# A change to a kernel

A Trainium2 kernel in raw Bass. Each change is traced through the code before it is run; then its result is given, and at the end why.

## The inputs

From the reference program:

~~~python
D_MODEL = 2048
BATCH = 1
SEQ = 128
DEPTH = 1
DEC_BATCH = 1
DEC_SEQ = 512
PAST_LEN = 128
GRID_W = 64
N_HEADS = 12
HEAD_DIM = 128
D_ATTN = N_HEADS * HEAD_DIM
D_SSM = 512
SSM_GROUP = 16
N_GROUPS = D_SSM // SSM_GROUP
STATE_DIM = 64
D_MIX = D_ATTN + D_SSM
D_IN = 3 * D_ATTN + D_SSM
WIN_H = 8
WIN_W = 16
Q_COL_BLOCK = 16
K_COL_BLOCK = 32
N_COL_BLOCKS = GRID_W // Q_COL_BLOCK
CTX_Q_BLOCK = 128
N_EXPERTS = 16
EXPERT_FF = 1024
CAPACITY_FACTOR = 2
EPS = 1e-6
NEG_INF = -1e30
kernel_name = "hymba_natten_s5_ec_diffusion_step"
~~~

The reference program's inputs, by name, type and shape:

~~~text
x_prompt: float32 [1, 128, 2048]
x_sample: float32 [1, 512, 2048]
cache_k: float32 [1, 1, 128, 12, 128]
cache_v: float32 [1, 1, 128, 12, 128]
state_ssm_re: float32 [1, 1, 2, 32, 64]
state_ssm_im: float32 [1, 1, 2, 32, 64]
c: float32 [1, 2048]
c_ctx: float32 [2048]
w_ada: float32 [1, 2048, 12288]
b_ada: float32 [1, 12288]
norm1_g: float32 [1, 2048]
norm2_g: float32 [1, 2048]
w_in: float32 [1, 2048, 5120]
q_norm_g: float32 [1, 128]
k_norm_g: float32 [1, 128]
rel_pos_bias: float32 [1, 12, 15, 31]
ssm_a_re: float32 [1, 2, 32, 64]
ssm_a_im: float32 [1, 2, 32, 64]
ssm_log_dt: float32 [1, 2, 32]
ssm_b_re: float32 [1, 2, 32, 64, 16]
ssm_b_im: float32 [1, 2, 32, 64, 16]
ssm_c_re: float32 [1, 2, 32, 16, 64]
ssm_c_im: float32 [1, 2, 32, 16, 64]
ssm_d: float32 [1, 512]
w_glu: float32 [1, 512, 512]
b_glu: float32 [1, 512]
w_out: float32 [1, 2048, 2048]
w_router: float32 [1, 2048, 16]
w_expert_gate: float32 [1, 16, 2048, 1024]
w_expert_up: float32 [1, 16, 2048, 1024]
w_expert_down: float32 [1, 16, 1024, 2048]
~~~

## The kernel

This version passes the check below. Parts that the changes do not touch are left out, as marked.

~~~python
from contextlib import ExitStack, contextmanager
import math
import numpy as np
import concourse.bass as bass
from concourse import mybir
F32 = mybir.dt.float32
U32 = mybir.dt.uint32
ALU = mybir.AluOpType
ACT = mybir.ActivationFunctionType
AX = mybir.AxisListType.X
P = 128
D = 2048
KT = D // P
N_CTX = 128
N_LAT = 512
TOK = N_CTX + N_LAT
TT = TOK // P
GRID_W = 64
ROWS = N_LAT // GRID_W
HEADS = 12
HD = 128
D_ATTN = HEADS * HD
D_SSM = 512
STATE = 64
SSM_C = 16
MIX_T = (D_ATTN + D_SSM) // P
CHUNKS_M = D_SSM // P
QS = 4
EXPERTS = 16
FF = 1024
CAP_L = 2 * N_LAT // EXPERTS
CAP_C = 2 * N_CTX // EXPERTS
SLOTS = CAP_L + CAP_C
EPS = 1e-6
NEG = -1e30
RPB_W = 31
RPB_H = 15
SPAN = 7 * RPB_W + 32 + 16
RPB_PAD = 16
SEG = 32
NSEG = N_LAT // SEG
BANK = 512
ADA_MIX = 2 * D // BANK
assert ADA_MIX // 2 == TT - 1, "a tile of x after every two pieces"
ADA_LATE = 4 * D // (8 * CHUNKS_M)
KEY_START = [0, 64, 192, 256]
VARIANT = [0, 1, 1, 2]
BIAS_OFF = [16, 8, 0]
START = 12
class Chain:
    def __init__(self, eng, sem):
        self.eng, self.sem, self.base, self.k = eng, sem, 0, 0
    def mark(self, ins):
        ins.then_inc(self.sem, 1)
        self.k += 1
    def wait(self):
        self.eng.wait_ge(self.sem, self.base + self.k)
    def link(self, ins):
        self.mark(ins)
        self.wait()
    @contextmanager
    def body(self, i, per):
        start, self.base, self.k = self.base + self.k, self.base + self.k + i * per, 0
        yield
        assert self.k == per, (self.k, per)
        self.base, self.k = start, 0
    def passed(self, n):
        self.base = self.base + n
def trunk_step(nc, t, out):
    ctx = ExitStack()
    with ctx:
        def sb(name, shape, dt=F32):
            return ctx.enter_context(nc.sbuf_tensor(name, shape, dt))
        free = []
        def sem(name):
            return ctx.enter_context(nc.semaphore(name))
        def free_sem(name, start=START):
            s = sem(name)
            free.append((s, start))
            return s
        def apart(eng):
            eng.sem_inc(s_steps, 1)
        mod_d = nc.dram_tensor("mod_rows", (2, 6 * D), F32, kind="Internal").ap()
        h2_d = nc.dram_tensor("h2_rows", (TOK, D), F32, kind="Internal").ap()
        PS = ctx.enter_context(nc.psum_tensor("PS", [P, 8 * BANK], F32))
        def bank(b, n=BANK, at=0):
            return PS[:, b * BANK + at:b * BANK + at + n]
        consts = sb("consts", [P, 352])
        ident, ones = consts[:, 0:128], consts[:, 128:256]
        masks = consts[:, 256:352].rearrange("p (v k) -> p v k", v=3)
        hT_ = sb("hT_", [P, KT * TOK])
# ... lines 92 to 108 left out
        work = sb("work", [P, 31880])
        used = [0]
        def at(start):
            used[0] = start
        def take(n, parts=P):
            a = used[0]
            used[0] += n
            assert used[0] <= 31880, used[0]
            return work[0:parts, a:a + n]
# ... lines 118 to 120 left out
        BT = take(2048).rearrange("p (m d c l) -> p m (d c l)", m=4, d=2, c=2)
        CT = take(3072).rearrange("p (m d c l) -> p m d c l", m=4, d=2, c=3)
# ... lines 123 to 202 left out
        ssq = take(TT * 4).rearrange("p (t n) -> p t n", t=TT)
        slot_gate = take(16, SLOTS)
        slot_row = take(16, SLOTS).bitcast(U32)
        row_now = [take(1, SLOTS).bitcast(U32) for _ in range(2)]
        at(0)
        RING = 3
        w_ring = [take(8192) for _ in range(RING)]
        gate2 = mixT_[0:SLOTS, 0:D]
        xs = [mixT_[0:SLOTS, D * (1 + i):D * (2 + i)] for i in range(2)]
        y_e = [mixT_[0:SLOTS, D * (3 + i):D * (4 + i)] for i in range(2)]
        xsT = [hT_[:, i * 1280:(i + 1) * 1280].rearrange("p (k s) -> p k s", k=KT) for i in range(2)]
        act_g = hT_[:, 2560:2560 + 8 * SLOTS]
        actT = hT_[:, 4608:4608 + 8 * SLOTS].rearrange("p (k s) -> p k s", k=8)
        s_eps = sem("s_eps")
        s_xsum = sem("s_xsum")
        s_root = free_sem("s_root")
# ... lines 219 to 310 left out
        s_x1out = sem("s_x1out")
# ... lines 312 to 321 left out
        s_slot = sem("s_slot")
        s_gate2 = sem("s_gate2")
        s_w = [sem(f"s_w{i}") for i in range(RING)]
        s_row = sem("s_row")
        s_gath = [sem(f"s_gath{i}") for i in range(2)]
        s_xsT = sem("s_xsT")
        s_xsev = sem("s_xsev")
        s_gu = free_sem("s_gu")
        s_sg = sem("s_sg")
        s_hh = free_sem("s_hh")
        s_dn = free_sem("s_dn")
        s_ye = free_sem("s_ye")
        s_scat = sem("s_scat")
        s_added = free_sem("s_added")
# ... lines 336 to 345 left out
        y_out, new_k, new_v, st_re, st_im = (out[n] for n in ("y", "new_k", "new_v", "st_re", "st_im"))
        w_in_v = t["w_in"].rearrange("(k p) n -> p k n", p=P)
        w_ada_v = t["w_ada"].rearrange("(k p) n -> p k n", p=P)
        w_out_v = t["w_out"].rearrange("(k p) n -> p k n", p=P)
        w_gate_v = t["w_gate"].rearrange("e (k p) n -> p e k n", p=P)
        w_up_v = t["w_up"].rearrange("e (k p) n -> p e k n", p=P)
        w_down_v = t["w_down"].rearrange("e (k p) n -> p e k n", p=P)
        def windows(a):
            if a == 4:
                return [(64, TT - 1, 0, P)]
            first = KEY_START[a]
            if first % P == 0:
                local = [(64, first // P, 0, P), (64 + P, first // P + 1, 0, P)]
            else:
                return [(0, first // P, 64, P), (P, first // P + 1, 0, P), (64 + 256, None, 0, P),
                        (2 * P, first // P + 2, 0, 64)]
            return local + [(64 + 256, None, 0, P)]
        def more_heads(g):
            return not isinstance(g, int) or g < HEADS - 1
        def heads_in_turn(eng, step):
            step(0, 0, 0, None)
            with eng.Fori(0, HEADS // 2 - 1) as i:
                step(2 * i + 1, 1, i, 2 * i)
                step(2 * i + 2, 0, i + 1, 2 * i + 1)
            step(HEADS - 1, 1, HEADS // 2 - 1, HEADS - 2)
            step(None, 0, None, HEADS - 1)
        block = ctx.enter_context(nc.Block())
        @block.sync
        def _(sp):
# ... lines 375 to 377 left out
            with sp.Fori(0, ADA_MIX // 2) as i:
                for s in range(2):
# ... lines 380 to 383 left out
                    apart(sp)
                    sp.dma_start(w_ada_ring[s], w_ada_v[:, :, bass.ds(n * BANK, BANK)]).then_inc(s_ada[s], 16)
                    sp.dma_start(b_ada_ring[s], t["b_ada"][:, bass.ds(n * BANK, BANK)].to_broadcast([2, BANK]))\
                        .then_inc(s_ada[s], 16)
# ... lines 388 to 407 left out
            def head_weights(h, s):
                for j in range(3):
                    sp.dma_start(w_qkv[s][:, :, j, :], w_in_v[:, :, bass.ds(h * P + j * D_ATTN, P)])\
                        .then_inc(s_wqkv[s], 16)
            def head_cache(h, s):
                sp.dma_start(kc_in[s], t["cache_k"][:, bass.ds(h * P, P)]).then_inc(s_cache[s], 16)
                sp.dma_start(vc[s], t["cache_v"][:, bass.ds(h * P, P)]).then_inc(s_cache[s], 16)
# ... lines 415 to 420 left out
            for qc in range(16):
                src = bass.AP(t["rpb"].tensor, qc, [[RPB_W, 8], [RPB_W * RPB_H, HEADS], [1, SPAN]])
                sp.dma_start(spans[qc * 8:(qc + 1) * 8, :, :], src).then_inc(s_span, 16)
            head_weights(1, 1)
            head_cache(1, 1)
# ... lines 426 to 441 left out
            for n in range(4):
                s = n % 2
                if n >= 2:
                    sp.wait_ge(s_omm, START + 5 * (n - 1))
                sp.dma_start(w_out_ring[s], w_out_v[:, :, n * BANK:(n + 1) * BANK]).then_inc(s_wout[s], 16)
                if n == 0:
                    sp.dma_start(x1, t["x"].rearrange("(t p) d -> p t d", p=P)).then_inc(s_xre, 16)
                if n >= 2:
                    sp.wait_ge(s_x1, START + 5 * (n - 1))
                for c in range(2):
                    sp.dma_start(gate1[s][:, c, :], mod_d[1 - c:2 - c, 2 * D + n * BANK:2 * D + (n + 1) * BANK]
                                 .to_broadcast([P, BANK])).then_inc(s_g1[s], 16)
            sp.wait_ge(s_pv, START + 5 * HEADS)
            sp.wait_ge(s_o, START + 5 * HEADS)
# ... lines 456 to 460 left out
                        .then_inc(s_n2load, 16)
            sp.dma_start(norm2, t["norm2"].to_broadcast([P, D])).then_inc(s_n2load, 16)
            sp.dma_start(w_r, t["w_router"].rearrange("(k p) e -> p k e", p=P)).then_inc(s_n2load, 16)
            def piece(e, j):
                dst = w_ring[j % RING].rearrange("p (u k n) -> p u k n", u=2, k=4)
                for u in range(2):
                    if j < 4:
                        src = (w_gate_v, w_up_v)[u][:, bass.ds(e, 1), 4 * j:4 * j + 4, :]
                    else:
                        src = w_down_v[:, bass.ds(e, 1), 4 * u:4 * u + 4, (j - 4) * 1024:(j - 3) * 1024]
                    sp.dma_start(dst[:, u], src.rearrange("p e k n -> p (e k) n")).then_inc(s_w[j % RING], 16)
            def rest_of_expert(e):
                sp.wait_ge(s_dn, START + 4 * e)
                apart(sp)
                piece(e, 2)
                for j in range(3, 6):
                    sp.wait_ge(s_gu, START + 4 * e + j - 2)
                    apart(sp)
                    piece(e, j)
            sp.wait_ge(s_omm, START + 5 * 4)
            piece(0, 0)
            piece(0, 1)
            sp.wait_ge(s_x1, START + 5 * 4)
            sp.wait_ge(s_h2, TT)
            with sp.Fori(0, EXPERTS - 1) as e:
                rest_of_expert(e)
                for j in range(2):
                    if j == 0:
                        sp.wait_ge(s_gu, START + 4 * e + 4)
                    else:
                        sp.wait_ge(s_dn, START + 4 * e + 2)
                    apart(sp)
                    piece(e + 1, j)
            rest_of_expert(EXPERTS - 1)
            sp.wait_ge(s_scat, 16 * EXPERTS)
        @block.scalar
        def _(act):
# ... lines 498 to 502 left out
            for dst, name in ((r_are, "a_re"), (r_aim, "a_im"), (r_h0r, "h0_re"), (r_h0i, "h0_im")):
                act.dma_start(dst, t[name]).then_inc(s_rows, 16)
            act.wait_ge(s_bzero, 2)
            for c, name in enumerate(("b_re", "b_im")):
                v = bexp[:, c, :].rearrange("p (t g e) -> p t g e", t=32, g=2)
                for g in range(2):
                    src = t[name].rearrange("(r g) p c -> g p r c", g=2)[g]
                    act.dma_start(v[64 * g:64 * g + 64, :, g, :], src).then_inc(s_bload, 16)
            for c, name in enumerate(("c_re", "c_im")):
                v = cexp[:, c, :].rearrange("p (t l) -> p t l", t=8)
                for q in range(QS):
                    for g in range(2):
                        src = t[name].rearrange("(m q g) c p -> q g c m p", q=QS, g=2)[q, g]
                        row = 32 * q + 16 * g
                        act.dma_start(v[row:row + 16, :, 64 * g:64 * g + 64], src).then_inc(s_cload, 16)
            act.wait_ge(s_pt, 1)
            act.wait_ge(s_pcol, 1)
# ... lines 520 to 527 left out
            def x_sums(i):
                act.wait_ge(s_x, 16 * (i + 1))
                act.wait_ge(s_xt, START + 4 * i)
                act.activation(x_n, x_in, ACT.Square, accum_out=small[:, 0:1]).then_inc(s_xsum, 1)
                act.wait_ge(s_xsum, i + 1)
                act.wait_ge(s_eps, 1)
                act.activation(small[:, 1:2], small[:, 0:1], ACT.Sqrt, bias=eps[:, :], scale=1 / D).then_inc(s_xss, 1)
            def x_turned(i):
                for b in range(4):
                    act.wait_ge(s_xt, START + 4 * i + b + 1)
                    act.activation(hT[:, 4 * b:4 * b + 4, bass.ds(i * P, P)], bank(4 + b).rearrange("p (k t) -> p k t", k=4),
                                   ACT.Copy).then_inc(s_xev, 1)
# ... lines 540 to 567 left out
            def context_phases(m, j):
                act.wait_ge(s_table, 8 * m + j + 1)
                act.activation(rot[j % 3][:, :, N_LAT:TOK], rot[j % 3][:, :, 0:N_CTX], ACT.Copy).then_inc(s_rot, 1)
# ... lines 571 to 639 left out
            def root(h, which):
                act.wait_ge(s_ss, START + 2 * h + which + 1)
                act.activation(rstd, bank(4, TOK), ACT.Sqrt, bias=eps[:, :], scale=1 / HD).then_inc(s_root, 1)
            def step(h, s, pair, g):
# ... lines 644 to 671 left out
                act.wait_ge(s_knev, START + h + 1)
                act.dma_start(new_k[:, bass.ds(h * P, P)], knat[s]).then_inc(s_kvout[s], 16)
                act.wait_ge(s_vmm, START + 2 * h + 2)
                act.activation(vS[s][:, 4, :], bank(2 * s + 1, P), ACT.Copy).then_inc(s_vev, 1)
                act.wait_ge(s_vev, START + 2 * h + 2)
                act.dma_start(new_v[:, bass.ds(h * P, P)], vS[s][:, 4, :]).then_inc(s_kvout[s], 16)
                slot(g, gs, 6)
            act.wait_ge(s_padz, 1)
            heads_in_turn(act, step)
            with act.Fori(0, 2) as i:
                for s in range(2):
                    n = 2 * i + s
                    for tt in range(TT):
                        act.wait_ge(s_x1, START + 5 * n + tt + 1)
                        act.wait_ge(s_ss2, START + 5 * n + tt)
                        act.activation(junk, x1[:, tt, bass.ds(n * BANK, BANK)], ACT.Square,
                                       accum_out=ssq[:, tt, bass.ds(n, 1)]).then_inc(s_ss2, 1)
            for tt in range(TT):
                act.wait_ge(s_ssum, tt + 1)
                act.activation(stat[:, tt, 5:6], stat[:, tt, 0:1], ACT.Sqrt, bias=eps[:, :], scale=1 / D).then_inc(s_nroot, 1)
            for tt in range(TT):
                act.wait_ge(s_h2, tt + 1)
                act.dma_start(y_out[tt * P:(tt + 1) * P, :], x1[:, tt, :]).then_inc(s_x1out, 16)
                act.dma_start(h2_d[tt * P:(tt + 1) * P, :], h2[tt % 2]).then_inc(s_h2out[tt % 2], 16)
                for b in range(4):
                    act.wait_ge(s_h2T, 4 * tt + b + 1)
# ... lines 698 to 705 left out
            act.wait_ge(s_h2out[1], 32)
            act.wait_ge(s_logit, TT)
            act.dma_start(gate2[0:CAP_L, :], mod_d[1:2, 5 * D:6 * D].to_broadcast([CAP_L, D])).then_inc(s_gate2, 16)
            act.dma_start(gate2[CAP_L:SLOTS, :], mod_d[0:1, 5 * D:6 * D].to_broadcast([CAP_C, D])).then_inc(s_gate2, 16)
            def tokens_out(e, s):
                for b in range(4):
                    act.wait_ge(s_xsT, 4 * e + b + 1)
                    act.activation(xsT[s][:, 4 * b:4 * b + 4, :].rearrange("p k s -> p (k s)"),
                                   bank(5 - b % 2, 4 * SLOTS), ACT.Copy).then_inc(s_xsev, 1)
            def expert(e, s, last=False):
                act.wait_ge(s_gu, START + 4 * e + 4)
                act.wait_ge(s_hh, START + 2 * e)
                act.activation(act_g[:, 0:6 * SLOTS], bank(0, 6 * SLOTS), ACT.Silu).then_inc(s_sg, 1)
                act.activation(act_g[:, 6 * SLOTS:8 * SLOTS], bank(1, 2 * SLOTS), ACT.Silu).then_inc(s_sg, 1)
                if not last:
                    tokens_out(e + 1, 1 - s)
            act.wait_ge(s_x1out, 16 * TT)
            tokens_out(0, 0)
            with act.Fori(0, EXPERTS // 2 - 1) as i:
                expert(2 * i, 0)
                expert(2 * i + 1, 1)
            expert(EXPERTS - 2, 0)
            expert(EXPERTS - 1, 1, last=True)
        @block.tensor
        def _(pe):
            def turn(dst, src, parts=P):
                return pe.transpose(dst, src, ident[0:parts, 0:parts])
            pe.wait_ge(s_const, 16)
            pe.wait_ge(s_small, 96)
            turn(bank(0, 26), prow, 26)
            turn(bank(0, 32, 32), crow, 32).then_inc(s_pt, 1)
            pe.wait_ge(s_rows, 80)
            pe.wait_ge(s_rdve, 3)
# ... lines 739 to 741 left out
            def turn_x(i):
                pe.wait_ge(s_xn, START + i + 1)
                pe.wait_ge(s_xev, START + 4 * i)
                for b in range(4):
                    for k in range(4):
                        last = turn(bank(4 + b, P, k * P), x_n[:, (4 * b + k) * P:(4 * b + k + 1) * P])
                    last.then_inc(s_xt, 1)
# ... lines 749 to 759 left out
            pe.wait_ge(s_bbar, 1)
            pe.wait_ge(s_xev, START + 4 * TT)
            for n in range(4):
                c, d = n // 2, n % 2
# ... lines 764 to 777 left out
            def bu(m, j):
                q, d = j // 2, j % 2
                pe.wait_ge(s_rmul, START + 8 * m + j)
                rows = slice(32 * q, 32 * q + 32)
                for c in range(2):
                    for col, n in ((0, N_LAT), (N_LAT, N_CTX)):
                        last = pe.matmul(bank(2 * c, n, col), BTm[rows, d, c, :], uT[rows, d, col:col + n],
                                         start=True, stop=True)
                last.then_inc(s_bu, 1)
            def y(m, j):
                q, d = j // 2, j % 2
                pe.wait_ge(s_back, START + 8 * m + j + 1)
                pe.wait_ge(s_backp, START + 8 * m + j + 1)
                if j == 0:
                    pe.wait_ge(s_yu, START + m)
                for col, n in ((0, N_LAT), (N_LAT, N_CTX)):
                    for x, kind in enumerate((0, 1, 2, 2)):
                        last = pe.matmul(bank(4, n, col)[32 * q:32 * q + 32, :], CTm[:, d, kind, 32 * q:32 * q + 32],
                                         back[:, x, col:col + n], start=(d == 0 and x == 0), stop=(d == 1 and x == 3))
                last.then_inc(s_y, 1)
            def late_rows(m, j):
                pe.wait_ge(s_late[j % 2], 32 * (4 * m + j // 2 + 1))
                pe.wait_ge(s_late_row, START + 8 * m + j - 1)
                dst = bank(6 + j % 2, ADA_LATE)[0:2, :]
                for k in range(KT):
                    pe.matmul(dst, cTv[:, :, k], w_late[j % 2][:, k, :], start=(k == 0), stop=False)
                pe.matmul(dst, ones[0:1, 0:2], b_late[j % 2], start=False, stop=True).then_inc(s_late_mm, 1)
# ... lines 805 to 884 left out
            def values(h, s, tile):
                if tile == 0:
                    pe.wait_ge(s_qn, h + 1)
                for k in range(KT):
                    last = pe.matmul(bank(2 * s, P, tile * P), hT[:, k, tile * P:(tile + 1) * P], w_qkv[s][:, k, 2, :],
                                     start=(k == 0), stop=(k == KT - 1))
                if tile >= 3:
                    last.then_inc(s_vmm, 1)
            def step(h, s, pair, g):
# ... lines 894 to 900 left out
                def part(which, dst, col, n, ks):
                    for k in ks:
                        last = pe.matmul(bank(dst, n, col), w_qkv[s][:, k, which, :], hT[:, k, col:col + n],
                                         start=(k == 0), stop=(k == KT - 1))
                    return last
# ... lines 906 to 938 left out
                pe.wait_ge(s_o, START + 5 * h - 1)
                turn(bank(5, P), kT[s][:, N_LAT:TOK]).then_inc(s_knT, 1)
                values(h, s, 4)
                slot(g, gs, 6)
# ... lines 943 to 978 left out
            pe.wait_ge(s_top, 1)
            turn(bank(0, 16)[0:SLOTS, :], top_v, 16)
            turn(bank(0, 16, 16)[0:SLOTS, :], top_f, 16).then_inc(s_topT, 1)
            def turn_tokens(e, s, landed):
                pe.wait_ge(s_gath[s], landed)
                for b in range(4):
                    if b >= 2:
                        pe.wait_ge(s_xsev, 4 * e + b - 1)
                    for k in range(4):
                        last = turn(bank(5 - b % 2, SLOTS, k * SLOTS), xs[s][:, (4 * b + k) * P:(4 * b + k + 1) * P], SLOTS)
                    last.then_inc(s_xsT, 1)
            def hidden_at(u, f):
                return bank(2 * u, SLOTS, f * SLOTS) if f < 6 else bank(1, SLOTS, (2 * u + f - 6) * SLOTS)
            def expert(e, s, pair, last_one=False):
                pe.wait_ge(s_xsev, 4 * e + 4)
                pe.wait_ge(s_hh, START + 2 * e)
                for j in range(4):
                    pe.wait_ge(s_w[j % RING], 32 * (2 * e + j // RING + 1))
                    w = w_ring[j % RING].rearrange("p (u k n) -> p u k n", u=2, k=4)
                    for k in range(4 * j, 4 * j + 4):
                        for u in range(2):
                            for f in range(8):
                                opens = k == 0 and (f == 0 or (f == 6 and u == 0))
                                last = pe.matmul(hidden_at(u, f), w[:, u, k % 4, f * P:(f + 1) * P], xsT[s][:, k, :],
                                                 start=opens, stop=(k == KT - 1), skip_group_check=True)
                    last.then_inc(s_gu, 1)
                if not last_one:
                    turn_tokens(e + 1, 1 - s, 16 * (pair + 1 + s))
                pe.wait_ge(s_hh, START + 2 * e + 2)
                for j in range(2):
                    pe.wait_ge(s_w[(4 + j) % RING], 32 * (2 * e + 2))
                    w = w_ring[(4 + j) % RING].rearrange("p (k n) -> p k n", k=8)
                    for c in range(2):
                        pe.wait_ge(s_ye, START + 4 * e + 2 * j + c - 1)
                        for k in range(8):
                            last = pe.matmul(bank(6 + c)[0:SLOTS, :], actT[:, k, :], w[:, k, c * BANK:(c + 1) * BANK],
                                             start=(k == 0), stop=(k == 7))
                        last.then_inc(s_dn, 1)
            turn_tokens(0, 0, 16)
            with pe.Fori(0, EXPERTS // 2 - 1) as i:
                expert(2 * i, 0, i)
                expert(2 * i + 1, 1, i)
            expert(EXPERTS - 2, 0, EXPERTS // 2 - 1)
            expert(EXPERTS - 1, 1, EXPERTS // 2 - 1, last_one=True)
        @block.vector
        def _(dve):
            ch = Chain(dve, s_dve)
            TT_, TS_, STT = dve.tensor_tensor, dve.tensor_scalar, dve.scalar_tensor_tensor
# ... lines 1027 to 1043 left out
            MAGIC = 1.5 * 2.0 ** 23
# ... lines 1045 to 1074 left out
            def x_norm(i):
                dve.wait_ge(s_xss, i + 1)
                ch.link(dve.reciprocal(small[:, 9:10], small[:, 1:2]))
                TS_(x_n, x_in, small[:, 9:10], None, ALU.mult).then_inc(s_xn, 1)
# ... lines 1079 to 1099 left out
            def rotate_in(m, j):
                dve.wait_ge(s_rot, 8 * m + j + 1)
                dve.wait_ge(s_bu, 8 * m + j + 1)
                R = rot[j % 3]
                for x, (src, ph) in enumerate(((0, 0), (2, 1), (2, 0), (0, 1))):
                    last = TT_(prod[j % 2][:, x], bank(src, TOK), R[:, ph], ALU.mult)
                last.then_inc(s_rmul, 1)
# ... lines 1107 to 1192 left out
            def normed(h, s, which, dst, src, gain, done):
                dve.wait_ge(s_root, START + 2 * h + which + 1)
                dve.reciprocal(rstd, rstd).then_inc(s_rstd, 1)
                dve.wait_ge(s_rstd, 2 * h + which + 1)
                STT(dst, bank(src, TOK), gain, rstd, ALU.mult, ALU.mult).then_inc(done, 1)
# ... lines 1198 to 1228 left out
            def norm(tt):
                c = 0 if tt < 4 else 1
                dve.wait_ge(s_nroot, tt + 1)
                ch.link(dve.reciprocal(stat[:, tt, 1:2], stat[:, tt, 5:6]))
                if tt >= 2:
                    dve.wait_ge(s_h2out[tt % 2], 16 * (tt // 2))
                    dve.wait_ge(s_h2T, 4 * (tt - 1))
                STT(h2[tt % 2], x1[:, tt, :], stat[:, tt, 1:2], scale2[:, c, :], ALU.mult, ALU.mult).then_inc(s_h2m, 1)
            def route(tt):
                dve.wait_ge(s_logit, tt + 1)
                dve.tensor_reduce(stat[:, tt, 2:3], bank(4 + tt % 2, 16), AX, ALU.max, negate=True).then_inc(s_nmx, 1)
                dve.wait_ge(s_eaff, tt + 1)
                ch.link(dve.reciprocal(stat[:, tt, 4:5], stat[:, tt, 3:4]))
                TS_(aff[:, tt, :], aff[:, tt, :], stat[:, tt, 4:5], None, ALU.mult).then_inc(s_aff, 1)
            for tt in range(TT + 1):
                if tt < TT:
# ... lines 1245 to 1265 left out
            ch.mark(dve.tensor_copy(slot_gate, bank(0, 16)[0:SLOTS, :]))
            dve.tensor_copy(slot_row, bank(0, 16, 16)[0:SLOTS, :]).then_inc(s_slot, 1)
            ch.wait()
            dve.wait_ge(s_gate2, 32)
            def expert(e, s):
                dve.wait_ge(s_gu, START + 4 * e + 4)
                dve.wait_ge(s_dn, START + 4 * e)
                hidden = actT.rearrange("p k s -> p (k s)")
                dve.wait_ge(s_sg, 2 * e + 1)
                TT_(hidden[:, 0:6 * SLOTS], bank(2, 6 * SLOTS), act_g[:, 0:6 * SLOTS], ALU.mult).then_inc(s_hh, 1)
                dve.wait_ge(s_sg, 2 * e + 2)
                TT_(hidden[:, 6 * SLOTS:8 * SLOTS], bank(1, 2 * SLOTS, 2 * SLOTS), act_g[:, 6 * SLOTS:8 * SLOTS], ALU.mult)\
                    .then_inc(s_hh, 1)
                dve.wait_ge(s_added, START + e)
                for j in range(4):
                    dve.wait_ge(s_dn, START + 4 * e + j + 1)
                    cols = slice(j * BANK, (j + 1) * BANK)
                    STT(y_e[s][:, cols], bank(6 + j % 2)[0:SLOTS, :], slot_gate[:, bass.ds(e, 1)], gate2[:, cols],
                        ALU.mult, ALU.mult).then_inc(s_ye, 1)
            with dve.Fori(0, EXPERTS // 2) as i:
                expert(2 * i, 0)
                expert(2 * i + 1, 1)
        @block.gpsimd
        def _(pool):
            ch = Chain(pool, s_pool)
            TT_ = pool.tensor_tensor
            pool.memset(mixT_[:, 4096:4096 + 2048], 0.0).then_inc(s_bzero, 1)
            pool.memset(cexp.rearrange("p c n -> p (c n)"), 0.0).then_inc(s_bzero, 1)
            def complex_product(re, im, a, b, scratch):
                t0, t1 = scratch
                ch.mark(TT_(t0, a[0], b[0], ALU.mult))
                ch.link(TT_(t1, a[1], b[1], ALU.mult))
                ch.link(TT_(re, t0, t1, ALU.subtract))
                ch.mark(TT_(t0, a[0], b[1], ALU.mult))
                ch.link(TT_(t1, a[1], b[0], ALU.mult))
                ch.link(TT_(im, t0, t1, ALU.add))
            pool.wait_ge(s_bload, 64)
            pool.wait_ge(s_pcol, 2)
            def spread(x):
                return x.rearrange("p (t n) -> p t n", t=32)
# ... lines 1306 to 1330 left out
            def table(m, j):
# ... lines 1332 to 1337 left out
                R = rot[j % 3]
                e1 = [E1m[:, c, d, q, :].unsqueeze(2).to_broadcast([P, NSEG, SEG]) for c in range(2)]
                e2 = [E2m[:, c, d, q, :].unsqueeze(1).to_broadcast([P, NSEG, SEG]) for c in range(2)]
                def grid(x):
                    return x[:, 0:N_LAT].rearrange("p (a s) -> p a s", a=NSEG)
# ... lines 1343 to 1352 left out
            def add_parts(m, j):
                n = 8 * m + j
                pool.wait_ge(s_rmul, START + n + 1)
                apart(pool)
                pool.wait_ge(s_scan, START + n)
                apart(pool)
                pr = prod[j % 2]
                ch.mark(TT_(rin[:, 0], pr[:, 0], pr[:, 1], ALU.add))
                TT_(rin[:, 1], pr[:, 2], pr[:, 3], ALU.subtract).then_inc(s_radd, 1)
# ... lines 1362 to 1409 left out
            for tt in range(TT):
                pool.wait_ge(s_h2m, tt + 1)
                apart(pool)
                TT_(h2[tt % 2], h2[tt % 2], shift2[:, 0 if tt < 4 else 1, :], ALU.add).then_inc(s_h2, 1)
            def gather(e, s):
                if not isinstance(e, int) or e > 1:
                    pool.wait_ge(s_scat, 16 * e - 16)
                    apart(pool)
                    pool.wait_ge(s_xsT, 4 * e - 4)
                    apart(pool)
                pool.tensor_copy(row_now[s], slot_row[:, bass.ds(e, 1)] if not isinstance(e, int) else
                                 slot_row[:, e:e + 1]).then_inc(s_row, 1)
                pool.wait_ge(s_row, e + 1)
                apart(pool)
                pool.indirect_dma_start(xs[s], None, h2_d, bass.IndirectOffsetOnAxis(ap=row_now[s], axis=0))\
                    .then_inc(s_gath[s], 16)
            def scatter(e, s):
                if not isinstance(e, int) or e > 0:
                    pool.wait_ge(s_scat, 16 * e)
                    apart(pool)
                pool.sem_inc(s_added, 1)
                pool.wait_ge(s_ye, START + 4 * e + 4)
                apart(pool)
                pool.indirect_dma_start(y_out, bass.IndirectOffsetOnAxis(ap=row_now[s], axis=0), y_e[s], None,
                                        compute_op=ALU.add).then_inc(s_scat, 16)
            pool.wait_ge(s_slot, 1)
            for s in range(2):
                pool.wait_ge(s_h2out[s], 16 * (3 - s))
            pool.wait_ge(s_logit, TT)
            gather(0, 0)
            gather(1, 1)
            pool.wait_ge(s_x1out, 16 * TT)
            scatter(0, 0)
            with pool.Fori(0, EXPERTS // 2 - 1) as i:
                gather(2 * i + 2, 0)
                scatter(2 * i + 1, 1)
                gather(2 * i + 3, 1)
                scatter(2 * i + 2, 0)
            scatter(EXPERTS - 1, 1)
            pool.wait_ge(s_scat, 16 * EXPERTS)
def kernel(**inputs):
    import numpy as _np
    import concourse.bacc as _bacc
    from concourse import mybir as _mybir
    from concourse.bass_utils import run_bass_kernel_spmd as _run
    a = {k: _np.asarray(v) for k, v in inputs.items()}
    lat = a["x_sample"][0].reshape(ROWS, GRID_W, D).transpose(1, 0, 2).reshape(N_LAT, D)
    q, k = _np.arange(16)[:, None], _np.arange(32)[None, :]
    first = [_np.maximum(q - 8, 0), q, _np.minimum(q + 8, 16)]
    mask = _np.stack([_np.where((k >= f) & (k < f + 16), 0.0, NEG) for f in first], 1)
    mask = _np.repeat(mask.reshape(16, 96), 8, axis=0)
    consts = _np.concatenate([_np.eye(P), _np.ones((P, P)), mask], axis=1).astype(_np.float32)
    arrays = {
        "x": _np.concatenate([lat, a["x_prompt"][0]], axis=0),
        "c_rows": _np.stack([a["c_ctx"], a["c"][0]]).reshape(32, P),
        "cache_k": a["cache_k"].reshape(P, D_ATTN), "cache_v": a["cache_v"].reshape(P, D_ATTN),
        "h0_re": a["state_ssm_re"].reshape(32, P), "h0_im": a["state_ssm_im"].reshape(32, P),
        "w_ada": a["w_ada"][0], "b_ada": a["b_ada"], "norm1": a["norm1_g"].reshape(16, P), "norm2": a["norm2_g"],
        "w_in": a["w_in"][0], "q_norm": a["q_norm_g"], "k_norm": a["k_norm_g"],
        "rpb": _np.pad(a["rel_pos_bias"][0, :, ::-1, ::-1].reshape(-1), RPB_PAD),
        "a_re": a["ssm_a_re"].reshape(32, P), "a_im": a["ssm_a_im"].reshape(32, P),
        "log_dt": a["ssm_log_dt"].reshape(32, 2),
        "b_re": a["ssm_b_re"].reshape(64, STATE, SSM_C), "b_im": a["ssm_b_im"].reshape(64, STATE, SSM_C),
        "c_re": a["ssm_c_re"].reshape(64, SSM_C, STATE), "c_im": a["ssm_c_im"].reshape(64, SSM_C, STATE),
        "ssm_d": a["ssm_d"].reshape(4, P), "w_glu": a["w_glu"][0], "b_glu": a["b_glu"].reshape(4, P),
        "w_out": a["w_out"][0], "w_router": a["w_router"][0],
        "w_gate": a["w_expert_gate"][0], "w_up": a["w_expert_up"][0], "w_down": a["w_expert_down"][0],
        "consts": consts,
    }
    nc = _bacc.Bacc("TRN2", target_bir_lowering=False, num_devices=1)
    arrays = {n: _np.ascontiguousarray(v) for n, v in arrays.items()}
    t = {n: nc.dram_tensor(f"in_{n}", v.shape, _mybir.dt.from_np(v.dtype), kind="ExternalInput").ap()
         for n, v in arrays.items()}
    shapes = {"y": (TOK, D), "new_k": (P, D_ATTN), "new_v": (P, D_ATTN), "st_re": (32, P), "st_im": (32, P)}
    out = {n: nc.dram_tensor(f"out_{n}", s, F32, kind="ExternalOutput").ap() for n, s in shapes.items()}
    trunk_step(nc, t, out)
    r = _run(nc, [{f"in_{n}": v for n, v in arrays.items()}], core_ids=[0]).results[0]
    y = r["out_y"]
    y_lat = y[0:N_LAT].reshape(GRID_W, ROWS, D).transpose(1, 0, 2).reshape(1, N_LAT, D)
    return (y[N_LAT:TOK].reshape(1, N_CTX, D), y_lat,
            r["out_new_k"].reshape(1, 1, N_CTX, HEADS, HD), r["out_new_v"].reshape(1, 1, N_CTX, HEADS, HD),
            r["out_st_re"].reshape(1, 1, 2, 32, STATE), r["out_st_im"].reshape(1, 1, 2, 32, STATE))
~~~

## The check

Each version is built for the chip and then run in the instruction-level simulator with its race detector on. The run must end, and the outputs must be finite and agree with the reference within bounds. A version can fail by a data race, a semaphore race, a deadlock, NaN or inf, wrong values, a read of memory that it has not written, or a refusal by the build. The simulator fills memory that was never written with NaN and refuses most reads of bytes that still belong to an earlier tile.

## Change 1, to the kernel above

~~~diff
--- before.py
+++ after.py
@@ -47,6 +47,7 @@
 VARIANT = [0, 1, 1, 2]
 BIAS_OFF = [16, 8, 0]
 START = 12
+RING_SLOTS = 8
 class Chain:
     def __init__(self, eng, sem):
         self.eng, self.sem, self.base, self.k = eng, sem, 0, 0
@@ -204,15 +205,14 @@
         slot_gate = take(16, SLOTS)
         slot_row = take(16, SLOTS).bitcast(U32)
         row_now = [take(1, SLOTS).bitcast(U32) for _ in range(2)]
-        at(0)
-        RING = 3
-        w_ring = [take(8192) for _ in range(RING)]
+        RING = RING_SLOTS
+        w_ring = [work[:, i * 4096:(i + 1) * 4096] for i in range(RING - 1)] + [hT_[:, 6144:6144 + 4096]]
         gate2 = mixT_[0:SLOTS, 0:D]
         xs = [mixT_[0:SLOTS, D * (1 + i):D * (2 + i)] for i in range(2)]
         y_e = [mixT_[0:SLOTS, D * (3 + i):D * (4 + i)] for i in range(2)]
         xsT = [hT_[:, i * 1280:(i + 1) * 1280].rearrange("p (k s) -> p k s", k=KT) for i in range(2)]
         act_g = hT_[:, 2560:2560 + 8 * SLOTS]
-        actT = hT_[:, 4608:4608 + 8 * SLOTS].rearrange("p (k s) -> p k s", k=8)
+        actT = [hT_[:, 3200 + i * 640:3840 + i * 640].rearrange("p (k s) -> p k s", k=8) for i in range(2)]
         s_eps = sem("s_eps")
         s_xsum = sem("s_xsum")
         s_root = free_sem("s_root")
@@ -326,10 +326,9 @@
         s_gath = [sem(f"s_gath{i}") for i in range(2)]
         s_xsT = sem("s_xsT")
         s_xsev = sem("s_xsev")
-        s_gu = free_sem("s_gu")
+        s_used = free_sem("s_used")
         s_sg = sem("s_sg")
         s_hh = free_sem("s_hh")
-        s_dn = free_sem("s_dn")
         s_ye = free_sem("s_ye")
         s_scat = sem("s_scat")
         s_added = free_sem("s_added")
@@ -347,9 +346,11 @@
         w_in_v = t["w_in"].rearrange("(k p) n -> p k n", p=P)
         w_ada_v = t["w_ada"].rearrange("(k p) n -> p k n", p=P)
         w_out_v = t["w_out"].rearrange("(k p) n -> p k n", p=P)
-        w_gate_v = t["w_gate"].rearrange("e (k p) n -> p e k n", p=P)
-        w_up_v = t["w_up"].rearrange("e (k p) n -> p e k n", p=P)
+        w_gate_v = t["w_gate"].rearrange("e (p k) n -> p e k n", p=P)
+        w_up_v = t["w_up"].rearrange("e (p k) n -> p e k n", p=P)
         w_down_v = t["w_down"].rearrange("e (k p) n -> p e k n", p=P)
+        def done_gate_up(e):
+            return 8 if isinstance(e, int) and e == 0 else 12 * e + 4
         def windows(a):
             if a == 4:
                 return [(64, TT - 1, 0, P)]
@@ -461,37 +462,43 @@
                         .then_inc(s_n2load, 16)
             sp.dma_start(norm2, t["norm2"].to_broadcast([P, D])).then_inc(s_n2load, 16)
             sp.dma_start(w_r, t["w_router"].rearrange("(k p) e -> p k e", p=P)).then_inc(s_n2load, 16)
-            def piece(e, j):
-                dst = w_ring[j % RING].rearrange("p (u k n) -> p u k n", u=2, k=4)
-                for u in range(2):
-                    if j < 4:
-                        src = (w_gate_v, w_up_v)[u][:, bass.ds(e, 1), 4 * j:4 * j + 4, :]
-                    else:
-                        src = w_down_v[:, bass.ds(e, 1), 4 * u:4 * u + 4, (j - 4) * 1024:(j - 3) * 1024]
-                    sp.dma_start(dst[:, u], src.rearrange("p e k n -> p (e k) n")).then_inc(s_w[j % RING], 16)
-            def rest_of_expert(e):
-                sp.wait_ge(s_dn, START + 4 * e)
-                apart(sp)
-                piece(e, 2)
-                for j in range(3, 6):
-                    sp.wait_ge(s_gu, START + 4 * e + j - 2)
-                    apart(sp)
-                    piece(e, j)
+            def piece(e, j, r):
+                dst = w_ring[r % RING]
+                if j < 8:
+                    src = (w_gate_v, w_up_v)[j % 2][:, bass.ds(e, 1), 4 * (j // 2):4 * (j // 2) + 4, :]
+                    dst = dst.rearrange("p (k n) -> p k n", k=4)
+                else:
+                    src = w_down_v[:, bass.ds(e, 1), 2 * (j - 8):2 * (j - 8) + 2, :]
+                    dst = dst.rearrange("p (k n) -> p k n", k=2)
+                sp.dma_start(dst, src.rearrange("p e k n -> p (e k) n")).then_inc(s_w[r % RING], 16)
             sp.wait_ge(s_omm, START + 5 * 4)
-            piece(0, 0)
-            piece(0, 1)
+            for j in range(4):
+                piece(0, j, j)
             sp.wait_ge(s_x1, START + 5 * 4)
             sp.wait_ge(s_h2, TT)
-            with sp.Fori(0, EXPERTS - 1) as e:
-                rest_of_expert(e)
-                for j in range(2):
-                    if j == 0:
-                        sp.wait_ge(s_gu, START + 4 * e + 4)
-                    else:
-                        sp.wait_ge(s_dn, START + 4 * e + 2)
-                    apart(sp)
-                    piece(e + 1, j)
-            rest_of_expert(EXPERTS - 1)
+            piece(0, 4, 4)
+            piece(0, 5, 5)
+            sp.wait_ge(s_slot, 1)
+            piece(0, 6, 6)
+            sp.wait_ge(s_x1out, 16 * TT)
+            piece(0, 7, 7)
+            def next_piece(e, j, r, before):
+                sp.wait_ge(s_used, START + before + r - RING + 1)
+                apart(sp)
+                piece(e, j, r)
+            with sp.Fori(0, EXPERTS // 2 - 1) as i:
+                for s in range(2):
+                    for j in range(8):
+                        next_piece(2 * i + 1 + s, j, 8 + 12 * s + j, 24 * i)
+                    for j in range(8, 12):
+                        next_piece(2 * i + s, j, 8 + 12 * s + j, 24 * i)
+            last = 24 * (EXPERTS // 2 - 1)
+            for j in range(8):
+                next_piece(EXPERTS - 1, j, 8 + j, last)
+            for j in range(8, 12):
+                next_piece(EXPERTS - 2, j, 8 + j, last)
+            for j in range(8, 12):
+                next_piece(EXPERTS - 1, j, 12 + j, last)
             sp.wait_ge(s_scat, 16 * EXPERTS)
         @block.scalar
         def _(act):
@@ -711,21 +718,21 @@
                 for b in range(4):
                     act.wait_ge(s_xsT, 4 * e + b + 1)
                     act.activation(xsT[s][:, 4 * b:4 * b + 4, :].rearrange("p k s -> p (k s)"),
-                                   bank(5 - b % 2, 4 * SLOTS), ACT.Copy).then_inc(s_xsev, 1)
-            def expert(e, s, last=False):
-                act.wait_ge(s_gu, START + 4 * e + 4)
+                                   bank(7, 4 * SLOTS), ACT.Copy).then_inc(s_xsev, 1)
+            def hidden(e):
+                act.wait_ge(s_used, START + done_gate_up(e))
                 act.wait_ge(s_hh, START + 2 * e)
                 act.activation(act_g[:, 0:6 * SLOTS], bank(0, 6 * SLOTS), ACT.Silu).then_inc(s_sg, 1)
                 act.activation(act_g[:, 6 * SLOTS:8 * SLOTS], bank(1, 2 * SLOTS), ACT.Silu).then_inc(s_sg, 1)
-                if not last:
-                    tokens_out(e + 1, 1 - s)
             act.wait_ge(s_x1out, 16 * TT)
             tokens_out(0, 0)
+            hidden(0)
+            tokens_out(1, 1)
             with act.Fori(0, EXPERTS // 2 - 1) as i:
-                expert(2 * i, 0)
-                expert(2 * i + 1, 1)
-            expert(EXPERTS - 2, 0)
-            expert(EXPERTS - 1, 1, last=True)
+                for s in range(2):
+                    hidden(2 * i + 1 + s)
+                    tokens_out(2 * i + 2 + s, s)
+            hidden(EXPERTS - 1)
         @block.tensor
         def _(pe):
             def turn(dst, src, parts=P):
@@ -979,47 +986,60 @@
             pe.wait_ge(s_top, 1)
             turn(bank(0, 16)[0:SLOTS, :], top_v, 16)
             turn(bank(0, 16, 16)[0:SLOTS, :], top_f, 16).then_inc(s_topT, 1)
-            def turn_tokens(e, s, landed):
-                pe.wait_ge(s_gath[s], landed)
-                for b in range(4):
-                    if b >= 2:
-                        pe.wait_ge(s_xsev, 4 * e + b - 1)
-                    for k in range(4):
-                        last = turn(bank(5 - b % 2, SLOTS, k * SLOTS), xs[s][:, (4 * b + k) * P:(4 * b + k + 1) * P], SLOTS)
-                    last.then_inc(s_xsT, 1)
+            def turn_four(e, s, b):
+                pe.wait_ge(s_xsev, 4 * e + b)
+                for k in range(4 * b, 4 * b + 4):
+                    last = turn(bank(7, SLOTS, (k - 4 * b) * SLOTS), xs[s][:, k::KT], SLOTS)
+                last.then_inc(s_xsT, 1)
             def hidden_at(u, f):
                 return bank(2 * u, SLOTS, f * SLOTS) if f < 6 else bank(1, SLOTS, (2 * u + f - 6) * SLOTS)
-            def expert(e, s, pair, last_one=False):
+            def landed(r, rounds):
+                pe.wait_ge(s_w[r % RING], 16 * (rounds + r // RING + 1))
+            def gate_up(e, s, r0, rounds):
                 pe.wait_ge(s_xsev, 4 * e + 4)
                 pe.wait_ge(s_hh, START + 2 * e)
+                for j in range(8):
+                    landed(r0 + j, rounds)
+                    u = j % 2
+                    w = w_ring[(r0 + j) % RING].rearrange("p (k n) -> p k n", k=4)
+                    for k in range(4 * (j // 2), 4 * (j // 2) + 4):
+                        for f in range(8):
+                            opens = k == 0 and (f == 0 or (f == 6 and u == 0))
+                            for h in range(2):
+                                last = pe.matmul(hidden_at(u, f)[64 * h:64 * h + 64, :],
+                                                 w[:, k % 4, f * P + 64 * h:f * P + 64 * h + 64], xsT[s][:, k, :],
+                                                 start=opens, stop=(k == KT - 1), skip_group_check=True)
+                    last.then_inc(s_used, 1)
+            def down(e, s, r0, rounds, tokens):
+                pe.wait_ge(s_hh, START + 2 * e + 2)
+                pe.wait_ge(s_ye, START + 4 * e)
                 for j in range(4):
-                    pe.wait_ge(s_w[j % RING], 32 * (2 * e + j // RING + 1))
-                    w = w_ring[j % RING].rearrange("p (u k n) -> p u k n", u=2, k=4)
-                    for k in range(4 * j, 4 * j + 4):
-                        for u in range(2):
-                            for f in range(8):
-                                opens = k == 0 and (f == 0 or (f == 6 and u == 0))
-                                last = pe.matmul(hidden_at(u, f), w[:, u, k % 4, f * P:(f + 1) * P], xsT[s][:, k, :],
-                                                 start=opens, stop=(k == KT - 1), skip_group_check=True)
-                    last.then_inc(s_gu, 1)
-                if not last_one:
-                    turn_tokens(e + 1, 1 - s, 16 * (pair + 1 + s))
-                pe.wait_ge(s_hh, START + 2 * e + 2)
-                for j in range(2):
-                    pe.wait_ge(s_w[(4 + j) % RING], 32 * (2 * e + 2))
-                    w = w_ring[(4 + j) % RING].rearrange("p (k n) -> p k n", k=8)
-                    for c in range(2):
-                        pe.wait_ge(s_ye, START + 4 * e + 2 * j + c - 1)
-                        for k in range(8):
-                            last = pe.matmul(bank(6 + c)[0:SLOTS, :], actT[:, k, :], w[:, k, c * BANK:(c + 1) * BANK],
-                                             start=(k == 0), stop=(k == 7))
-                        last.then_inc(s_dn, 1)
-            turn_tokens(0, 0, 16)
+                    landed(r0 + j, rounds)
+                    w = w_ring[(r0 + j) % RING].rearrange("p (k n) -> p k n", k=2)
+                    for k in range(2):
+                        for c in range(4):
+                            last = pe.matmul(bank(3 + c)[0:SLOTS, :], actT[s][:, 2 * j + k, :],
+                                             w[:, k, c * BANK:(c + 1) * BANK],
+                                             start=(j == 0 and k == 0), stop=(j == 3 and k == 1))
+                    last.then_inc(s_used, 1)
+                    if tokens is not None:
+                        if j == 0:
+                            pe.wait_ge(s_gath[tokens[1]], tokens[2])
+                        turn_four(tokens[0], tokens[1], j)
+            for e in range(2):
+                pe.wait_ge(s_gath[e], 16)
+                for b in range(4):
+                    turn_four(e, e, b)
+                if e == 0:
+                    gate_up(0, 0, 0, 0)
             with pe.Fori(0, EXPERTS // 2 - 1) as i:
-                expert(2 * i, 0, i)
-                expert(2 * i + 1, 1, i)
-            expert(EXPERTS - 2, 0, EXPERTS // 2 - 1)
-            expert(EXPERTS - 1, 1, EXPERTS // 2 - 1, last_one=True)
+                for s in range(2):
+                    gate_up(2 * i + 1 + s, 1 - s, 8 + 12 * s, 3 * i)
+                    down(2 * i + s, s, 16 + 12 * s, 3 * i, (2 * i + 2 + s, s, 16 * (i + 2)))
+            last_round = 3 * (EXPERTS // 2 - 1)
+            gate_up(EXPERTS - 1, 1, 8, last_round)
+            down(EXPERTS - 2, 0, 16, last_round, None)
+            down(EXPERTS - 1, 1, 20, last_round, None)
         @block.vector
         def _(dve):
             ch = Chain(dve, s_dve)
@@ -1267,24 +1287,29 @@
             dve.tensor_copy(slot_row, bank(0, 16, 16)[0:SLOTS, :]).then_inc(s_slot, 1)
             ch.wait()
             dve.wait_ge(s_gate2, 32)
-            def expert(e, s):
-                dve.wait_ge(s_gu, START + 4 * e + 4)
-                dve.wait_ge(s_dn, START + 4 * e)
-                hidden = actT.rearrange("p k s -> p (k s)")
+            def hidden(e, s):
+                dve.wait_ge(s_used, START + done_gate_up(e))
+                dst = actT[s].rearrange("p k s -> p (k s)")
                 dve.wait_ge(s_sg, 2 * e + 1)
-                TT_(hidden[:, 0:6 * SLOTS], bank(2, 6 * SLOTS), act_g[:, 0:6 * SLOTS], ALU.mult).then_inc(s_hh, 1)
+                TT_(dst[:, 0:6 * SLOTS], bank(2, 6 * SLOTS), act_g[:, 0:6 * SLOTS], ALU.mult).then_inc(s_hh, 1)
                 dve.wait_ge(s_sg, 2 * e + 2)
-                TT_(hidden[:, 6 * SLOTS:8 * SLOTS], bank(1, 2 * SLOTS, 2 * SLOTS), act_g[:, 6 * SLOTS:8 * SLOTS], ALU.mult)\
+                TT_(dst[:, 6 * SLOTS:8 * SLOTS], bank(1, 2 * SLOTS, 2 * SLOTS), act_g[:, 6 * SLOTS:8 * SLOTS], ALU.mult)\
                     .then_inc(s_hh, 1)
+            def result(e, s):
                 dve.wait_ge(s_added, START + e)
+                dve.wait_ge(s_used, START + 12 * e + (20 if not isinstance(e, int) or e < EXPERTS - 1 else 16))
                 for j in range(4):
-                    dve.wait_ge(s_dn, START + 4 * e + j + 1)
                     cols = slice(j * BANK, (j + 1) * BANK)
-                    STT(y_e[s][:, cols], bank(6 + j % 2)[0:SLOTS, :], slot_gate[:, bass.ds(e, 1)], gate2[:, cols],
+                    STT(y_e[s][:, cols], bank(3 + j)[0:SLOTS, :], slot_gate[:, bass.ds(e, 1)], gate2[:, cols],
                         ALU.mult, ALU.mult).then_inc(s_ye, 1)
-            with dve.Fori(0, EXPERTS // 2) as i:
-                expert(2 * i, 0)
-                expert(2 * i + 1, 1)
+            hidden(0, 0)
+            with dve.Fori(0, EXPERTS // 2 - 1) as i:
+                for s in range(2):
+                    hidden(2 * i + 1 + s, 1 - s)
+                    result(2 * i + s, s)
+            hidden(EXPERTS - 1, 1)
+            result(EXPERTS - 2, 0)
+            result(EXPERTS - 1, 1)
         @block.gpsimd
         def _(pool):
             ch = Chain(pool, s_pool)
~~~

### Trace

1. The diff, hunk by hunk.
 - `RING_SLOTS = 8`. The ring becomes seven slots of 4096 words in `work` (0..28672) plus `hT_[:, 6144:10240]`.
 - `actT` becomes two buffers, `hT_` 3200..3840 and 3840..4480. `act_g` stays at 2560..3200.
 - `s_gu` and `s_dn` are replaced by `s_used`, one increment per piece.
 - The gate and up views become `(p k)`, and the down view stays `(k p)`. `done_gate_up` is new.
 - SP: 12 pieces per expert, one DMA each (16 per piece), first pieces staged behind waits, then `next_piece`.
 - ACT: token copies come from bank 7, and `hidden` waits on `s_used`.
 - PE: `turn_four` on bank 7 with `xs[s][:, k::KT]`, gate_up in 64-column halves, down into banks 3..6.
 - DVE: `hidden` and `result` are split.

2. Sizes. SLOTS = 64+16 = 80. `act_g` is 640 words, 2560..3200. `actT[0]` is 3200..3840 and `actT[1]` 3840..4480. `xsT` covers 0..2560. Slot 7 is 6144..10240, and `hT_` has 16*640 = 10240 words. All are disjoint and in bounds.

3. Does ring slot 6 (24576..28672) overlap the small tiles `ssq`, `slot_gate`, `slot_row`, `row_now`? The old ring used 0..24576, so 24576..28672 is new ground. The start of that last take group is in left-out lines; `work` ends at 31880. `used[0]` is not read after `at(0)`, so removing it is harmless. The place of those tiles cannot be formed. Piece 6 waits for `s_slot`, which follows top-k, so the author places router scratch there and the survivors above 28672. Undecidable from the printed lines.

4. The piece order on SP is r = 0..7 for expert 0 gate/up. In the loop, r = 8+12s+j for gate/up of 2i+1+s, j 0..7, giving 8..15 at s=0. Down of 2i+s with j 8..11 gives 16..19. For s=1: 20..27, then 28..31. Each trip advances 24 = 3 rounds of 8, so slots stay aligned. PE: gate_up(2i+1+s, r0 = 8+12s), down r0 = 16+12s. These match. Tail SP: 8..15, 16..19, then 12+8..12+11 = 20..23. PE uses 8, 16, 20. These match.

5. Landed counts. Piece r is the (r//8+1)-th in its slot, so the wait is 16*(rounds + r//8 + 1). `landed(r0+j, 3i)` gives exactly that. At most one DMA per slot is outstanding, because `next_piece` waits for the previous occupant to be used. `s_w` is not a free_sem, so it starts at 0, as before.

6. `next_piece` waits `s_used >= START + before + r - 7`. For r=8 that is one piece used (r=0). Use order on PE equals r order: gate_up(0), gate_up(1), down(0), gate_up(2), down(1). Middle trip i=3, r=20: before 72, count 85 in all; global piece 92 reuses global piece 84, the 85th. Correct. Matmuls complete in program order on the tensor engine, as the Trainium skill's tensor-engine page states.

7. First slots. Before the change, piece(0,0) and piece(0,1) wrote work 0..16384 after `s_omm` reached 20. Now pieces 0..3 write 0..16384, the same bytes. Pieces 4 and 5 write 16384..24576 after `s_x1` and `s_h2`, which is where old piece 2 (16384..24576) went, after `s_x1`, `s_h2` and `s_dn` at START. Same ordering. Does the old `s_dn >= START` add order? It is the free-sem initial value, so no real one. This closes.

8. Piece 6 after `s_slot` 1: DVE has copied slot_row, which follows PE, ACT and Pool router work. Are `h2`, `scale2`, `shift2`, `norm2`, `w_r` at 24576..28672? Readers of h2: ACT's store to h2_d, `s_h2out`. Is SP ordered behind it? `s_slot` comes from DVE after the topT turn on PE, after top-k on aff, after `s_logit`. PE reads h2 for `s_h2T`; DVE's STT for tt=5... TT=5, so tt up to 4. h2[0] at tt=4 is stored by ACT with `s_h2out[0]` reaching 48, and nothing in the `s_slot` chain printed waits for that on DVE after tt=4. The printed waits: norm(4) waits `s_h2out[0] >= 32`; 48 is awaited by pool before gather. Whether h2 lies in slot 6 is in left-out lines; h2 may sit anywhere. If it were in 16384..24576, pieces 4 and 5 after `s_h2` alone would already race in the passing code. The two h2 tiles need 4096 words, exactly a slot's size.

9. Is there another guard? ACT waits `s_h2out[1] >= 32` before gate2; lines 698 to 705 may wait `s_h2out[0]` for 48. Those waits precede `s_gate2`, on which DVE waits only after `s_slot`. SP's only guard is `s_slot`. The author delays piece 7 by `s_x1out`, so hT_ 6144..10240 is taken as x1 or its neighbour. Placement for slot 6 stays unseen, so no fault can be read from it.

10. Piece 7 writes `hT_` 6144..10240 after `s_x1out` 80. ACT copies tokens into `xsT` at `hT_` 0 after that same wait, so x1 lies over `hT_`. x1 is 5*2048 = 10240 words, exactly `hT_`. Other x1 readers finish before: `s_h2` TT on SP follows DVE norms through `s_h2m`; the ssq squares precede by the root chain. Closed.

11. PSUM. Gate lies in bank 0 (f<6, 480 words) and bank 1 (160 words), up in bank 2 and bank 1 at 160..320. Down uses banks 3..6 and tokens bank 7. Does the first-matmul flag reach every cell? For u=0, k=0: f=0 opens bank 0 and f=6 opens bank 1. u=1 arrives in piece 1, f=0 opens bank 2, and f=6,7 find bank 1's up columns still clear. The PSUM page says bits are cleared per bank and quadrant. Halves h=0 and h=1 cover quadrants 0-1 and 2-3, each opened separately by its own matmul. Bank 1's u=1 columns were not written since the opening: clear, so overwrite. Good. Column tiles are 64 wide at partitions 0 and 64, both legal starts. K is 128, so both are row tile 0, which allows sharing a bank.

12. Permutation. Gate view `(p k)`: row d = p*16+k. `xs[:, k::16]` element p is column 16p+k. These match, and 128 elements result. The down view's k = 2(j-8)+m against `actT[:, 2j+k]`, feature f*128+p, matches. Piece source shape [p, 1*4, 1024] = 4096 words; down [p, 2, 2048] = 4096. Both fit.

13. Token flow. turn_four(e,b) waits `s_xsev` 4e+b, so bank 7 is free. `tokens_out` b waits `s_xsT` 4e+b+1. xsT[s] for e+2 is overwritten during down(e): ACT waits `s_xsT` from down(e), issued after gate_up(e+1), and in-order PE completion ends gate_up(e) reads. ACT order: tokens 0, hidden 0, tokens 1, hidden 1, tokens 2. PE: turn 0, gate_up 0, turn 1, gate_up 1, down 0 with turn 2. hidden(0) waits 8 and is met. hidden(1) waits 16 and is met. Down(0) waits `s_hh` 2, met after hidden(0). turn 2 b=1 needs ACT past hidden(1), which needs `s_hh` 2 and used 16. No cycle.

14. gate_up(e) waits `s_hh` 2e, that is hidden(e-1) done with banks 0..2; DVE's read of bank 1 follows `s_sg`, so ACT is done too. hidden(e) used counts: e=1 gives 16, e=2 gives 28 = 8+8+4+8. e=15: 184 = 8+12*14+8. Correct. result(e): 12e+20 is 20 at e=0, and e=14 gives 188 = 184+4. e=15: 180+16 = 196, but 188 pieces are used before down(15) and 192 after it.

15. Checking that total: 12 pieces times 16 experts is 192. `12*e + 16` at e=15 is 196 if hidden's count is 184. Recounting: `12*e` at 15 is 180, hidden(15) = 184, and result(15) = 180 + 16 = 196. The text is `START + 12 * e + (20 ... else 16)`; e=14: 168+20 = 188, right. For e=15 the needed value is 192, that is +12. With 192 increments in all, 196 is never reached, unless START absorbs it: s_used starts by `free_sem` at START = 12. Increments: gate_up(0) 8; the loop 7 trips of 2*(8+4) = 24 gives 168, so 176; gate_up(15) 184; down(14) 188; down(15) 192. The wait asks START+196.

16. Is `e` an int there? `result(EXPERTS - 1, 1)` passes 15, and `e < EXPERTS - 1` is false, so 16 is taken.

17. Consequence: DVE stops at its last result, `s_ye` stays at START+60, Pool's scatter(15) waits START+64, and SP and Pool wait `s_scat` 256. No other increment of `s_used` exists in the printed code. This holds on every schedule.

18. Remaining places. down(e) waits `s_ye` 4e; result(e-1) precedes it. gather(e+2) waits `s_scat` 16(e+1) and `s_xsT` 4(e+2)-4 = 4(e+1), tokens for e read; xs[s] safe. gather(2) needs scatter(0), which needs result(0), down(0). But PE in down(0) after j=0 waits `s_gath[0] >= 32`, which is gather(2). gather(2) waits `s_scat >= 16`, since `16 * e - 16` is 16 at e=2, that is scatter(0) complete. scatter(0) waits `s_ye >= START + 4`, result(0), which waits `s_used >= START + 20`, all four pieces of down(0).

19. PE has issued only piece j=0 of down(0), so `s_used` stands at 8+8+1 = 17, not 20. The pool lines are unchanged by the diff's printed hunks, and the gather guard `e > 1` applies for 2i+2 at i=0: loop variable, not int, wait value 16. So PE waits for Pool, Pool for DVE, DVE for PE: a closed cycle at the first trip. Counted again: initial gathers are 0 and 1, `s_gath[0]` is 16; the demand is 16*(0+2) = 32. The cycle stands and is met well before step 15's wait.

20. Weighing. The ring layout question of steps 3 and 8 is unseen. The first certain failure is the cycle in down(0) of the first trip; the unreachable wait at expert 15 is a second hang behind it. A builder or race report could come earlier only from unseen placement. The forecast is that the run stops with PE on `s_gath[0]`, Pool on `s_scat` or `s_ye`, and DVE on `s_used`.

Verdict before the run: it deadlocks (chance of passing: 3 in 100).

### Result

The version deadlocked.

~~~text
DeadlockException: Deadlock detected!
simulate(): machine quiescent with 6 timeline(s) still parked — deadlock:
  Core 0: PE waits for PL, PL waits for DVE, DVE waits for PE.
  The program has branches, so an instruction said to be still to come may never run.
  Core 0: PE is stuck at I-8297 (FusedRegOps, just before kernel.py:739): s_gath0 (Sem227) is 16 and must be >= 32. PL I-8089 (DMACopy, kernel.py:1449) would add 16, but comes 14 instructions after I-8051, where PL is stuck.
  Core 0: PL is stuck at I-8051 (EventSemaphore, just before kernel.py:1458): s_ye (Sem234) is 12 and must be >= 16. DVE I-7439 (TensorScalarPtr, kernel.py:1303) would add 1, but comes 1 instruction after I-8344, where DVE is stuck; 15 more instructions would add to it.
  Core 0: DVE is stuck at I-8344 (FusedRegOps, just before kernel.py:1303): s_used (Sem231) is 29 and must be >= 32. PE I-4520 (Matmult, kernel.py:1009) adds 1 on each pass of its loop, and PE is stuck in that loop at I-8297; 39 more instructions would add to it.
  Core 0: SP is stuck at I-542 (EventSemaphore, just before kernel.py:473): s_used (Sem231) is 29 and must be >= 30. PE I-4520 (Matmult, kernel.py:1009) adds 1 on each pass of its loop, and PE is stuck in that loop at I-8297; 39 more instructions would add to it.
  Core 0: ACT is stuck at I-1739 (Activation, kernel.py:720): s_xsT (Sem229) is 8 and must be >= 9. PE I-5012 (Matmult, kernel.py:739) would add 1, but comes 4 instructions after I-8297, where PE is stuck; 7 more instructions would add to it.
~~~

## Trying a fix

Steps 18 and 19: PE lacks `s_gath0` 32, Pool `s_ye` 16, DVE `s_used` 32 against 29. Gathers must precede the scatter two experts back, with scatter's row kept apart from `row_now`; delaying the turns would undo their overlap. Step 15's 196 must become 192.

~~~diff
--- before.py
+++ after.py
@@ -206,4 +206,5 @@
         slot_row = take(16, SLOTS).bitcast(U32)
         row_now = [take(1, SLOTS).bitcast(U32) for _ in range(2)]
+        row_out = hT_[0:SLOTS, 4608:4609].bitcast(U32)
         RING = RING_SLOTS
         w_ring = [work[:, i * 4096:(i + 1) * 4096] for i in range(RING - 1)] + [hT_[:, 6144:6144 + 4096]]
@@ -1298,5 +1299,5 @@
             def result(e, s):
                 dve.wait_ge(s_added, START + e)
-                dve.wait_ge(s_used, START + 12 * e + (20 if not isinstance(e, int) or e < EXPERTS - 1 else 16))
+                dve.wait_ge(s_used, START + 12 * e + (20 if not isinstance(e, int) or e < EXPERTS - 1 else 12))
                 for j in range(4):
                     cols = slice(j * BANK, (j + 1) * BANK)
@@ -1439,6 +1440,4 @@
             def gather(e, s):
                 if not isinstance(e, int) or e > 1:
-                    pool.wait_ge(s_scat, 16 * e - 16)
-                    apart(pool)
                     pool.wait_ge(s_xsT, 4 * e - 4)
                     apart(pool)
@@ -1453,8 +1452,11 @@
                     pool.wait_ge(s_scat, 16 * e)
                     apart(pool)
-                pool.sem_inc(s_added, 1)
+                pool.tensor_copy(row_out, slot_row[:, bass.ds(e, 1)] if not isinstance(e, int) else
+                                 slot_row[:, e:e + 1]).then_inc(s_added, 1)
+                pool.wait_ge(s_added, START + e + 1)
+                apart(pool)
                 pool.wait_ge(s_ye, START + 4 * e + 4)
                 apart(pool)
-                pool.indirect_dma_start(y_out, bass.IndirectOffsetOnAxis(ap=row_now[s], axis=0), y_e[s], None,
+                pool.indirect_dma_start(y_out, bass.IndirectOffsetOnAxis(ap=row_out, axis=0), y_e[s], None,
                                         compute_op=ALU.add).then_inc(s_scat, 16)
             pool.wait_ge(s_slot, 1)
@@ -1465,10 +1467,14 @@
             gather(1, 1)
             pool.wait_ge(s_x1out, 16 * TT)
+            gather(2, 0)
             scatter(0, 0)
-            with pool.Fori(0, EXPERTS // 2 - 1) as i:
-                gather(2 * i + 2, 0)
+            with pool.Fori(0, EXPERTS // 2 - 2) as i:
+                gather(2 * i + 3, 1)
                 scatter(2 * i + 1, 1)
-                gather(2 * i + 3, 1)
+                gather(2 * i + 4, 0)
                 scatter(2 * i + 2, 0)
+            gather(EXPERTS - 1, 1)
+            scatter(EXPERTS - 3, 1)
+            scatter(EXPERTS - 2, 0)
             scatter(EXPERTS - 1, 1)
             pool.wait_ge(s_scat, 16 * EXPERTS)
~~~

Every gather now needs only the earlier turn of its `xs` buffer, so PE's demand inside `down` is met before Pool waits for `s_ye`. `row_out` is rewritten after the previous scatter's full count and lies in `hT_` bytes the old `actT` used, free after `s_x1out`. The copy carries `s_added`. The total of 192 meets the last wait. Remaining risk: a later race or a layout fault that the hang hid. Chance of passing: 77 in 100.

The patched version passed the check.

The patched version ends and passes; it was not run on a chip. The new Pool order, with the `s_scat` wait gone from `gather`, cures the cycle and keeps the turns inside `down`; `s_added` now comes after a row copy. The forecast's "needs only the earlier turn" is false: `gather(2 * i + 3, 1)` also queues behind the scatter of expert `2 * i`, which waits for `s_ye`, but only for the expert before the one whose `down` asks for this gather. That `row_out`'s bytes are free rests partly on left-out lines. The 192 was not tested alone.

## Why change 1 failed

The rule comes from the code and from the Trainium skill's page "Debugging Trainium Hangs": a set of semaphore waits that cannot be satisfied never ends. In the starting kernel PE asked for `gather(2)` only after all of `down(0)`, so `scatter(0)` could finish first. For the second fault: a wait above the total of all increments never passes.

A chip would be harmed too: the engines wait on the same semaphores, so the kernel would hang (not run).

The trace in hindsight. The forecast of the trace was right; steps 18 and 19 decided it. Step 13 is false in "No cycle.": it tested only PE and ACT waits, and the cycle runs through `s_gath`; step 18 put it right. Step 17 is false in "SP and Pool wait `s_scat` 256": Pool would stop earlier, at `s_ye` in `scatter(15)`. The second fault is real by the code, but no run showed it; the patched version asks for 180 + 12 = 192 and does not have it. Steps 3, 8 and 9, and step 10 for the place of `x1`, rested on left-out lines; the pass of the patched version, which has the same ring, speaks against a harmful overlap but does not show where `h2` and the small tiles lie.

To carry over. When a change makes one engine wait for a later item's data in the middle of the current item's work, check that the producer's queue issues that item before any instruction that needs the current item finished, and that none of that item's own waits needs it either. After piece counts change, compare the last item's wait with the total number of increments.
